# A change to a kernel

A Trainium2 kernel in raw Bass. Each change is traced through the code before it is run; then its result is given, and at the end why.

## The inputs

From the reference program:

~~~python
D_MODEL = 1024
BATCH = 1
SEQ = 256
DEPTH = 1
HEAD_DIM = 64
A_HEADS = 4
B_HEADS = 4
C_HEADS = 8
C_KV_HEADS = 2
A_W = A_HEADS * HEAD_DIM
B_W = B_HEADS * HEAD_DIM
C_QW = C_HEADS * HEAD_DIM
C_KVW = C_KV_HEADS * HEAD_DIM
N_BRANCH = 3
IN_SIZES = (A_W, A_W, A_W, B_W, B_W, B_W, B_HEADS, C_QW, C_KVW, C_KVW, D_MODEL, D_MODEL, D_MODEL)
IN_COLS = sum(IN_SIZES)
MOBA_BLOCK = 256
MOBA_TOPK = 3
Q_BLOCK = 128
WINDOW = 128
NUM_BUCKETS = 32
MAX_DISTANCE = 4096
D_FF = 2816
CONV_WIDTH = 3
EPS = 1e-6
NEG = -1e30
SCALE = HEAD_DIM ** -0.5
MEM_LEN = 256
D_MIX = D_MODEL
D_RWKV = D_MIX // 2
D_CONV = D_MIX - D_RWKV
RWKV_HEAD = 64
RWKV_HEADS = D_RWKV // RWKV_HEAD
CONV_WIDTH_2 = 31
DECAY_LORA = 64
AAA_LORA = 64
MV_LORA = 32
GATE_LORA = 128
XA_HEADS = 4
XA_HEAD_DIM = D_MODEL // XA_HEADS
D_FF_2 = -(-8 * D_MODEL // (3 * 256)) * 256
RMS_EPS = 1e-6
LN_EPS = 1e-5
GN_EPS = 64e-5
DECAY_SCALE = math.exp(-0.5)
N_RWKV_COLS = 3 * D_RWKV + DECAY_LORA + AAA_LORA + GATE_LORA
def setup_inputs(seed=0):
    out = dict(first_inputs(seed))
    for name, value in second_inputs(seed + 1).items():
        if name != "x":
            out[name + "_2"] = value
    return out
def setup_inputs(seed=0):
    import zlib
    import numpy as np
    out = dict(_drawn_inputs(seed))
    spreads = {}
    factors = {'sinks': 3.041, 'conv_b': 2.691, 'conv_ln_b_2': 4.463, 'k_k_2': 7.708, 'lnx_b_2': 5.841}
    for name, (base, spread) in spreads.items():
        noise = np.random.default_rng([zlib.crc32(name.encode()), seed]).standard_normal(out[name].shape)
        drawn = base * np.exp(spread * noise) if base else spread * noise
        out[name] = __import__('jax').numpy.asarray(drawn.astype(out[name].dtype))
    for name, factor in factors.items():
        out[name] = (out[name] * factor).astype(out[name].dtype)
    return out
~~~

## The kernel

This version passes the check below. Parts that the changes do not touch are left out, as marked.

~~~python
import math
from contextlib import ExitStack
import numpy as np
import concourse.bass as bass
from concourse import mybir
F32 = mybir.dt.float32
F32R = mybir.dt.float32r
ALU = mybir.AluOpType
ACT = mybir.ActivationFunctionType
AX = mybir.AxisListType
P = 128
T = 256
# ... lines 13 to 24 left out
CHUNK = 64
# ... lines 26 to 90 left out
LATE_PARTS = (("ident32", 32), ("heads", 32), ("center", P), ("spread", 4 * P))
# ... lines 92 to 117 left out
SEMAPHORES = (
# ... lines 119 to 130 left out
    "lora_in", "lora_ready", "lora_out", "logw_ready", "cum2_ready", "decay_ready", "kk_ready",
# ... lines 132 to 143 left out
        self.engine, self.semaphore, self.count, self.turn, self.per_turn = engine, semaphore, 0, None, 0
# ... lines 145 to 152 left out
def build(nc, x_in, mem_in, weights, fb_w, pairs_vec, vec_in, rows_in, masks_in, late_in, onehot_in, table_in,
          row_small, lora_in, bias_scratch, out):
    with ExitStack() as ctx:
        def sb(name, shape, dt=F32, where=ctx):
            return where.enter_context(nc.sbuf_tensor(name, shape, dt))
        sems = {name: ctx.enter_context(nc.semaphore(name)) for name in SEMAPHORES}
        raw_in = [ctx.enter_context(nc.semaphore(f"raw_in_{s}")) for s in range(RAW)]
        out_freed = [sems["out_freed_0"], sems["out_freed_1"]]
        ps = ctx.enter_context(nc.psum_tensor("ps", [P, 8, 512], F32))
# ... lines 162 to 182 left out
        def m(name):
            at, width = MASKS[name]
            return masks[:, at:at + width]
# ... lines 186 to 224 left out
        wa = xn[:, 1, 0:2 * T].rearrange("p (a n) -> p a n", a=2)
        rs = xn[:, 1, 2 * T:3 * T]
        mg = xn[:, :, :].rearrange("p a n -> p (a n)").rearrange("p (k n) -> p k n", k=KD)
        def mixed_tiles(i):
            if i == IN2["lora"]:
                return (wa[:, 0, :], 12), (wa[:, 1, :], 13)
# ... lines 231 to 234 left out
        lora_w = row_gain[:, :].rearrange("p (a n) -> p a n", a=2)
# ... lines 236 to 246 left out
        def chunk_rows(c):
            return slice(64 * (c % 2), 64 * (c % 2) + 64)
# ... lines 249 to 261 left out
        def banks(b, count):
            return ps[:, b:b + count, :].rearrange("p a n -> p (a n)")
# ... lines 264 to 289 left out
        def _(pool):
# ... lines 291 to 325 left out
            pool.dma_start(lora_w[:, :, :], lora_in).then_inc(sems["lora_in"], 16)
            pool.wait_ge(sems["lora_out"], 3)
# ... lines 328 to 331 left out
        def _(act):
# ... lines 333 to 506 left out
            def mix_base(u, tiles):
                src = unit(u)
                for c, (dst, mu) in enumerate(tiles):
# ... lines 510 to 520 left out
            def lora_sigmoid(j, name, vec_name):
                act.wait_ge(sems["lora_out"], j + 1)
                for t in range(4):
                    A(rt(name, t), banks(2 + 2 * j, 2)[:, t * T:(t + 1) * T], ACT.Sigmoid,
                      bias=vec[:, VEC[vec_name] + t:VEC[vec_name] + t + 1]).then_inc(sems["logw_ready"], 1)
            n0, u0 = FIRST_SLAB["in2"], FIRST_UNIT["in2"]
            for i in range(11):
# ... lines 528 to 533 left out
                if i == 1:
                    wait_unit(u0)
                    A(wa[:, 1, :], wa[:, 1, :], ACT.Sigmoid).then_inc(sems["lora_ready"], 1)
                    A(wa[0:64, 0, :], wa[0:64, 0, :], ACT.Tanh).then_inc(sems["lora_ready"], 1)
                elif i == 3:
                    lora_sigmoid(0, "w", "w0")
                    lora_sigmoid(1, "a", "a0")
                    act.wait_ge(sems["lora_out"], 3)
                    A(rwide("g"), banks(6, 2), ACT.Copy).then_inc(sems["logw_ready"], 1)
# ... lines 543 to 545 left out
                elif i == 6:
# ... lines 547 to 550 left out
                    A(rwide("P"), rwide("P"), ACT.Exp, scale=-DECAY_SCALE).then_inc(sems["decay_ready"], 1)
                    act.wait_ge(sems["kkmax_ready"], 1)
                    A(rs[:, :], rs[:, :], ACT.Sqrt).then_inc(sems["kkrs_ready"], 1)
# ... lines 554 to 557 left out
            def to_token_rows(n, i, b):
                act.wait_ge(sems["tok_ready"], n)
                A(tok[:, i, :, :].rearrange("p a n -> p (a n)"), banks(b, 2), ACT.Copy).then_inc(sems["tok_evac"], 1)
# ... lines 561 to 568 left out
            def memory_until(point):
                while memory_items[0] < MEM_DONE[point]:
                    j = memory_items[0] - 1
                    if j == 2:
                        u = FIRST_UNIT["mem_b"] + 2
                        evacuated(u, A(wa[:, 0, :], unit(u)[:, 0:T], ACT.Sqrt, scale=1.0 / 512, bias=m("ln_eps")))
# ... lines 575 to 581 left out
            A(rwide("Pinv"), banks(6, 2), ACT.Copy).then_inc(sems["mv_evac"], 1)
            for c in range(CHUNKS):
                memory_until(f"r{c}")
                if c > 0:
                    act.wait_ge(sems["y2_mm"], c)
                    for e in range(2):
                        er = slice(64 * e, 64 * e + 64)
# ... lines 589 to 609 left out
            A(rs[:, :], bank(FIRST_UNIT["mem_c"] % 2)[:, 0:T], ACT.Sqrt, scale=1.0 / HD, bias=m("gn_eps"))\
# ... lines 611 to 620 left out
            sumsq("y1", lambda t: banks(4 + 2 * t, 2), acc_tile("out2"))
# ... lines 622 to 668 left out
            sumsq("y3", lambda t: banks(4 + 2 * t, 2), acc_tile("wo2"))
# ... lines 670 to 693 left out
            sumsq("y5", lambda t: banks(4 + 2 * t, 2), acc_tile("down2"))
        @block.vector
        def _(dve):
# ... lines 697 to 824 left out
            for qt, cols in enumerate((slice(0, P), slice(P, 384))):
# ... lines 826 to 886 left out
            def add_acc(name):
                for t in range(TT):
# ... lines 889 to 892 left out
                    V.tensor_tensor(x[:, t, :], x[:, t, :], banks(4 + 2 * t, 2), ALU.add).then_inc(sems["x_ready"], 1)
# ... lines 894 to 973 left out
            def mix_shifted(i):
# ... lines 975 to 977 left out
                for c, (dst, mu) in enumerate(mixed_tiles(i)):
# ... lines 979 to 984 left out
            for i in range(11):
# ... lines 986 to 1004 left out
                        do(V.tensor_tensor_scan(out=rt("P", t), data0=m("scan"), data1=rt("w", t), initial=0.0,
                                                op0=ALU.mult, op1=ALU.add))
# ... lines 1007 to 1017 left out
                elif i == 6:
                    dve.wait_ge(sems["kksum_ready"], 1)
                    V.tensor_scalar(rs[:, :], ps[:, 3, 0:T], 1e-24, None, ALU.max).then_inc(sems["kkmax_ready"], 1)
                elif i == 7:
                    dve.wait_ge(sems["kkrs_ready"], 1)
                    V.reciprocal(rs[:, :], rs[:, :]).then_inc(sems["kkinv_ready"], 1)
# ... lines 1024 to 1026 left out
                    do(V.tensor_copy(pc[:, :, :], r4("P")[:, :, CHUNK - 1:T:CHUNK]))
                elif i == 8:
                    dve.wait_ge(sems["kkb_ready"], 2)
                    do(V.tensor_tensor(rwide("kk"), rwide("kk"), banks(2, 2), ALU.mult))
# ... lines 1031 to 1050 left out
            def masked(i):
                dst, mask = products[i]
                dve.wait_ge(sems["prod1_ready"], i + 1)
                V.tensor_tensor(dst, banks(4 if i else 2, 2).rearrange("p (u n) -> p u n", u=16),
# ... lines 1055 to 1057 left out
            def first_inverse(dst, q, got, mask, signal):
                us = slice(8 * q, 8 * q + 8)
# ... lines 1060 to 1073 left out
            for level in range(1, LEVELS):
                for q in range(2):
                    us = slice(8 * q, 8 * q + 8)
# ... lines 1077 to 1083 left out
                if level == LEVELS - 1:
                    dve.wait_ge(sems["bonus_ready"], 1)
                    V.tensor_tensor(rwide("v"), banks(4, 2), rwide("v"), ALU.mult).then_inc(sems["bonus_evac"], 1)
                    splits(n_b + 2)
                for q in range(2):
                    us = slice(8 * q, 8 * q + 8)
# ... lines 1090 to 1094 left out
                for q in range(2):
                    us = slice(8 * q, 8 * q + 8)
# ... lines 1097 to 1106 left out
            for c in range(CHUNKS):
                rows, mt = chunk_rows(c), c // 2
# ... lines 1109 to 1123 left out
                V.tensor_scalar(u_side[rows, :, :, :].rearrange("p e t n -> p e (t n)"), ps[rows, 4:6, T:2 * T], -1.0, None,
# ... lines 1125 to 1146 left out
                elif c == 1:
                    u = FIRST_UNIT["mem_b"] + 2
                    wait_unit(u)
                    do(V.reciprocal(wa[:, 0, :], wa[:, 0, :]))
                    settle()
                    V.tensor_tensor(cacc[:, :, :], cacc[:, :, :], wa[:, 0, :].unsqueeze(1).broadcast_to([P, 4, T]),
# ... lines 1153 to 1156 left out
            V.tensor_tensor(rwide("w"), rwide("w"), banks(6, 2), ALU.add).then_inc(sems["ysum_ready"], 1)
# ... lines 1158 to 1162 left out
            for half in range(2):
                span = slice(half * 512, half * 512 + 512)
# ... lines 1165 to 1167 left out
            V.reciprocal(rs[:, :], rs[:, :]).then_inc(sems["ginv_ready"], 1)
            splits(n_o + 1)
            for half in range(2):
                span = slice(half * 512, half * 512 + 512)
# ... lines 1172 to 1182 left out
            def add_normed(name, acc, gain):
                dve.wait_ge(sems["row_gain_in"], 16 * (gain + 1))
                for t in range(TT):
                    do(V.scalar_tensor_tensor(out=xn[:, t, :], in0=banks(4 + 2 * t, 2), scalar=inverse_rms(name, t),
# ... lines 1187 to 1254 left out
        def _(pe):
            mm = nc.tensor.matmul
# ... lines 1257 to 1266 left out
            def three(dst, left, right, first, last):
                mm(dst, left[0], right[0], start=first, stop=False)
                mm(dst, left[0], right[1], start=False, stop=False)
                return mm(dst, left[1], right[0], start=False, stop=last)
            def features(n, u, fill, turn=0, tiles=2, between=None):
                bank_free(u, turn)
                hi, lo = slab(n, turn)
                for c in range(tiles):
                    if c and between:
                        between()
                    for k in range(KD):
                        if fill is not None and c == 0:
                            operand(fill, k)
                        w = slice(k * T + c * P, k * T + (c + 1) * P)
# ... lines 1281 to 1296 left out
            def token_products(name, left, ready, then=None):
                n0, count = FIRST_SLAB[name], dict(STAGE_SLABS)[name]
                for i in range(count):
                    hi, lo = slab(n0 + i)
                    ready(i)
                    for t in range(TT):
                        for kk in range(2):
                            k = 2 * i + kk
                            a = [part[:, k, t * P:(t + 1) * P] for part in left]
                            for half in range(2):
                                w = slice(kk * D + half * 512, kk * D + half * 512 + 512)
# ... lines 1308 to 1315 left out
            def token_narrow(n, u, first, width, between=None):
                hi, lo = slab(n)
                at = 0 if width == T else T
                for t in range(TT):
                    if t and between:
                        between()
                    for k in range(KD):
                        w = slice(k * T + first, k * T + first + width)
# ... lines 1324 to 1330 left out
            mm(ps[0:4, 6, 0:BIAS_ROW], table[:, 0:4], onehot[:, 0, :], start=True, stop=True)
            mm(ps[0:8, 7, 0:BIAS_ROW], table[:, 4:12], onehot[:, 1, :], start=True, stop=True)\
# ... lines 1333 to 1343 left out
            def forget_gates():
                pe.wait_ge(sems["fb_split"], 1)
                pe.wait_ge(sems["bias_row_ready"], 2)
                for k in range(KD):
                    w = slice(4 * k, 4 * k + 4)
# ... lines 1349 to 1351 left out
            def forget_sums():
                pe.wait_ge(sems["cum_row_ready"], 1)
                pe.wait_ge(sems["scores_freed"], 2)
                for t in range(TT):
                    last = mm(ps[:, 2, 4 * t:4 * t + 4], forget[:, 3, t * P:(t + 1) * P], ident[0:4, 0:4], start=True,
                              stop=True)
                last.then_inc(sems["cum_ready"], 1)
            def scores(g, after):
# ... lines 1360 to 1362 left out
                for pair in range(2):
                    qtile, ktile = {"A": (pair, 2 + pair), "B": (4 + pair, 6 + pair), "C": (8 + 2 * (g - 2) + pair, 12)}[kind]
                    for qt, cols in enumerate((slice(0, P), slice(P, 384))):
                        for i in range(2):
                            rows = slice(64 * i, 64 * i + 64)
                            last = mm(ps[:, 2 + 2 * pair + i, cols], qkT[rows, qtile, qt * P:(qt + 1) * P],
                                      qkT[rows, ktile, 0:(qt + 1) * P], start=True, stop=True)
# ... lines 1370 to 1378 left out
            def weighted_values(o):
# ... lines 1380 to 1383 left out
                for t, cols in enumerate((slice(0, T), slice(T, 384))):
                    for i in range(2):
                        col = {"A": 128 * pair + 64 * i, "B": 256 + 128 * pair + 64 * i, "C": 512 + 64 * i}[HEAD_GROUPS[g][0]]
                        last = mm(ps[64 * i:64 * i + 64, 6 + o % 2, t * P:T], v_tok[:, t, col:col + 64],
# ... lines 1388 to 1409 left out
            qkv_slab(6)
            qkv_slab(7)
            qkv_slab(8, transposed(1))
            values(1)
            scores(2, u0 + 7)
            def gate_slab(i, between=None):
                n, u = gate_place(i)
                used(features(n, u, None, between=between))
            def project(branch):
                stage, depth = "proj_" + "abc"[branch], (2, 2, 4)[branch]
                n, u, width = FIRST_SLAB[stage], FIRST_UNIT[stage], (D, D, 512)[branch]
                for q in range(4):
                    if q == 0 or branch == 2 and q == 2:
                        hi, lo = slab(n + q // 2)
                    bank_free(u + q)
                    at = q % 2 if branch == 2 else q
                    for c in range(2):
                        for k in range(depth):
                            w = slice(k * width + (2 * at + c) * P, k * width + (2 * at + c + 1) * P)
                            last = three(ps[:, (u + q) % 2, c * T:(c + 1) * T], (hi[:, w], lo[:, w]),
                                         (oT_hi[:, 2 * branch + k, :], oT_lo[:, 2 * branch + k, :]), k == 0, k == depth - 1)
                    used(last) if UNIT_SIGNAL[u + q][0] == "slab_used" else unit_done(last)
            for i in range(3):
                gate_slab(i)
            gate_slab(3, transposed(2))
            values(2)
            scores(3, u0)
            pe.wait_ge(sems["oT_lo_ready"], 2)
            project(0)
            for i in range(4, 7):
                gate_slab(i)
            gate_slab(7, transposed(3))
            values(3)
            pe.wait_ge(sems["oT_lo_ready"], 4)
            project(1)
            for i in range(8, 12):
                gate_slab(i)
            pe.wait_ge(sems["oT_lo_ready"], 8)
            project(2)
            hT = (hT_hi, hT_lo)
            token_products("w_o", hT, lambda i: operand(FILL["merged"], 2 * i + 1))
            transposes("ln2")
            def feed_loop(name, fill):
                n0, u0 = FIRST_SLAB[name], FIRST_UNIT[name]
                for j in range(2):
                    used(features(n0 + j, u0 + j, fill if j == 0 else None))
                with pe.Fori(0, (PAIRS - 1) // 2) as turn:
                    for j in range(2, 6):
                        used(features(n0 + j, u0 + j, None, turn))
            gT = (gT_hi, gT_lo)
            feed_loop("up", FILL["ln2"])
            def down_ready(i):
                if i == 5:
                    for u in (FIRST_UNIT["mem_a"] - 2, FIRST_UNIT["mem_a"] - 1):
                        pe.wait_ge(out_freed[u % 2], u // 2 + 1)
                    transposes("mem")
                pe.wait_ge(sems["g_lo_ready"], i + 1)
            def memory_slab(i):
                n, u = mem_place(i)
                bank_free(u)
                hi, lo = slab(n)
                for c in range(2):
                    for k in range(KD):
                        part = slice(c * P, (c + 1) * P)
                        if i < 4:
                            w = slice(k * T + c * P, k * T + (c + 1) * P)
                            left, right = (hi[:, w], lo[:, w]), (hTm_hi[:, k, :], hTm_lo[:, k, :])
                        else:
                            w = slice(k * T, (k + 1) * T)
                            left, right = (hTm_hi[:, k, part], hTm_lo[:, k, part]), (hi[:, w], lo[:, w])
                        last = three(ps[:, u % 2, c * T:(c + 1) * T], left, right, k == 0, k == KD - 1)
                        if c == 1 and k == KD - 1:
                            used(last)
                        yield
            token_products("down", gT, down_ready)
            operand(FILL["mem"], KD - 1)
            for i in range(MEM_A):
                for _ in memory_slab(i):
                    pass
            transposes("g0")
# ... lines 1490 to 1507 stand in the diff
            def to_tokens(b, name):
                for mt in range(TT):
                    for t in range(4):
                        last = nc.tensor.transpose(ps[:, b + mt, t * P:(t + 1) * P], rt(name, t)[:, mt * P:(mt + 1) * P],
                                                   ident)
                last.then_inc(sems["tok_ready"], 1)
            def convolve():
                pe.wait_ge(sems["taps_ready"], PE_TILES)
                u = FIRST_UNIT["in2"] + IN2["value"][0]
                pe.wait_ge(out_freed[u % 2], u // 2 + 1)
                for t in range(PE_TILES):
                    for r in range(TAPS_PER_GROUP):
                        for i in range(4):
                            for j in range(TAP_GROUPS):
                                tap = TAPS_PER_GROUP * j + r
                                if tap == TAPS:
                                    continue
                                rows = slice(32 * i, 32 * i + 32)
                                last = mm(ps[32 * j:32 * j + 32, 4 + i, t * T:t * T + T], tap_diag[t][rows, tap, :],
                                          glu[rows, t, tap:tap + T], start=(r == 0),
                                          stop=(r == TAPS_PER_GROUP - 1 or tap == TAPS - 1))
                last.then_inc(sems["conv_mm"], 1)
            def conv_totals():
                pe.wait_ge(sems["conv_evac"], 4)
                for i in range(4):
                    last = mm(ps[32 * i:32 * i + 32, 4, :], m("ident32"), partial[:, i, :], start=True, stop=True)
                last.then_inc(sems["conv_sum"], 1)
            n0, u0 = FIRST_SLAB["in2"], FIRST_UNIT["in2"]
            pe.wait_ge(sems["late_in"], 16)
            for i in range(11):
                used(features(n0 + i, u0 + i, FILL["g0"] if i == 0 else None))
                if i == 2:
                    loras()
                elif i == 6:
                    pe.wait_ge(sems["kksq_ready"], 1)
                    head_rows(3, "r", "kksum_ready")
                elif i == 7:
                    pe.wait_ge(sems["logw_ready"], 9)
                    convolve()
                elif i == 8:
                    pe.wait_ge(sems["kkinv_ready"], 1)
                    spread(2, "kkb_ready")
                    conv_totals()
            def pair_products(i):
                left, right = (("beta", "kk"), ("k", "kk"), ("k", "r"), ("beta", "r"))[i]
                for t in range(4):
                    for mt in range(TT):
                        for e in range(2):
                            for half in range(2):
                                rows, cols = slice(64 * e, 64 * e + 64), slice((2 * mt + half) * CHUNK, (2 * mt + half + 1) * CHUNK)
                                at = (2 * t + mt) * CHUNK
                                last = mm(ps[64 * half:64 * half + 64, (4 if i else 2) + e, at:at + CHUNK],
                                          rt(left, t)[rows, cols], rt(right, t)[rows, cols], start=True, stop=True)
                last.then_inc(sems["prod1_ready"], 1)
            def blockwise(b, left, right, into_turned, from_turned, signal):
                for j in range(8):
                    for q in range(2):
                        for r in range(2):
                            rows, to = chunk_rows(r + q * from_turned), chunk_rows(r + q * into_turned)
                            last = mm(ps[to, b + q, j * CHUNK:(j + 1) * CHUNK], left[rows, 8 * q + j, :],
                                      right(rows, 8 * q + j), start=True, stop=True)
                        if j == 7:
                            last.then_inc(sems[signal], 1)
            def stacked(a):
                return lambda rows, u: a[rows, u, :]
            def conv_moment(u, src):
                bank_free(u)
                for t in range(4):
                    last = mm(ps[:, u % 2, 0:T], ones_all, src[:, t, :], start=(t == 0), stop=(t == 3))
                unit_done(last)
            def memory_groups():
                pe.wait_ge(sems["cacc_ready"], PE_TILES)
                pe.wait_ge(sems["conv_dve"], 1)
                conv_moment(u0 + 11, cacc)
                yield
                for j in range(MEM_B):
                    if j == 2:
                        pe.wait_ge(sems["csq_ready"], 1)
                        conv_moment(FIRST_UNIT["mem_b"] + 2, csq)
                        yield
# ... lines 1588 to 1595 left out
            for t in range(4):
                for mt in range(TT):
                    for half in range(2):
                        cols, at = slice((2 * mt + half) * CHUNK, (2 * mt + half + 1) * CHUNK), (2 * t + mt) * CHUNK
                        last = mm(ps[chunk_rows(half + 1), 4, at:at + CHUNK], rt("beta", t)[64:128, cols],
# ... lines 1601 to 1605 left out
            blockwise(2, LT, lambda rows, u: m("ident_st")[rows, :], 0, 0, "l_mm")
# ... lines 1607 to 1609 left out
            for level in range(1, LEVELS):
# ... lines 1611 to 1622 left out
                else:
                    pe.wait_ge(sems["rk_ready"], 1)
                    for t in range(4):
                        last = mm(banks(4, 2)[:, t * T:(t + 1) * T], ones_head, rt("Pprev", t), start=True, stop=True)
# ... lines 1627 to 1638 left out
            for c in range(CHUNKS):
                mt, rows = c // 2, chunk_rows(c)
                for t, e in heads:
                    at = (2 * t + e) * 64
                    last = mm(ps[turned_rows(c, e), 6 + e, (4 * mt + t) * 64:(4 * mt + t + 1) * 64],
                              by_k[rows, 8 * e + 2 * t + mt, :], tok[rows, 0, mt, at:at + 64], start=True, stop=True)
# ... lines 1645 to 1647 left out
            for c in range(CHUNKS):
                mt, rows = c // 2, chunk_rows(c)
                chunk = slice(c * CHUNK, (c + 1) * CHUNK)
                if c > 0:
# ... lines 1652 to 1654 left out
                    for t, e in heads:
                        last = mm(ps[turned_rows(c, e), 2 + e, t * 64:(t + 1) * 64], rt("kk", t)[64 * e:64 * e + 64, chunk],
# ... lines 1657 to 1660 left out
                for t, e in heads:
                    turned = turned_rows(c, e)
                    last = mm(ps[rows, 4 + e, T + t * 64:T + (t + 1) * 64], tt_st[turned, 8 * e + 2 * t + mt, :],
                              r_side[turned, e, t, :], start=True, stop=True)
                last.then_inc(sems["u_mm"], 1)
                if c > 0:
                    for t, e in heads:
                        er = slice(64 * e, 64 * e + 64)
                        last = mm(ps[er, 2 + e, T + t * CHUNK:T + (t + 1) * CHUNK], state[er, c % 2, t, :],
# ... lines 1670 to 1673 left out
                if c < CHUNKS - 1:
                    for t, e in heads:
                        at, er = (2 * t + e) * 64, slice(64 * e, 64 * e + 64)
                        mm(ps[er, 5, t * HD:(t + 1) * HD], tok[rows, 1, mt, at:at + 64], tok[rows, 0, mt, at:at + 64],
                           start=True, stop=False)
                        last = mm(ps[er, 5, t * HD:(t + 1) * HD], tok[rows, 2, mt, at:at + 64], u_side[rows, e, t, :],
                                  start=False, stop=True)
                    last.then_inc(sems["s_mm"], 1)
                for t, e in heads:
                    at, er, u = (2 * t + e) * 64, slice(64 * e, 64 * e + 64), 8 * e + 2 * t + mt
                    dst = banks(6, 2)[er, t * T + c * CHUNK:t * T + (c + 1) * CHUNK]
                    mm(dst, tok[rows, 0, mt, at:at + 64], by_kr[rows, u, :], start=True, stop=False)
                    last = mm(dst, u_side[rows, e, t, :], by_br[rows, u, :], start=False, stop=True)
# ... lines 1687 to 1690 left out
            for t in range(4):
                last = mm(banks(2, 2)[:, t * T:(t + 1) * T], m("center"), rt("w", t), start=True, stop=True)
# ... lines 1693 to 1697 left out
            def out_ready(i):
                if i == 1:
                    pe.wait_ge(sems["ginv_ready"], 1)
                    spread(2, "gb_ready")
# ... lines 1702 to 1710 left out
            def cross_scores(h):
# ... lines 1712 to 1714 left out
                for qt in range(TT):
                    for j in range(2):
                        last = mm(ps[:, 2 + h % 2, qt * T:(qt + 1) * T], q2T[:, 2 * h + j, qt * P:(qt + 1) * P],
# ... lines 1718 to 1726 left out
            def cross_values(h):
                pe.wait_ge(sems["xpT_evac"], h + 1)
                for j in range(2):
                    for mt in range(TT):
                        last = mm(ps[:, CROSS_OUT[h], j * T:(j + 1) * T], vm[:, mt, (2 * h + j) * P:(2 * h + j + 1) * P],
# ... lines 1732 to 1757 left out
def shape_constants():
    j, i = np.arange(P)[:, None], np.arange(P)[None, :]
    same = j // CHUNK == i // CHUNK
# ... lines 1761 to 1770 left out
    parts["spread"] = np.concatenate([j == 32 * t + i // HD for t in range(4)], axis=1)
# ... lines 1772 to 1784 left out
    for kind, allowed in enumerate((dist >= 0, (dist >= 0) & (dist < P))):
        onehot[np.where(allowed, bucket, NUM_BUCKETS), kind, np.arange(BIAS_ROW)] = np.where(allowed, 1.0, NEG)
    return masks, late, onehot
def kernel(**inputs):
# ... lines 1789 to 1793 left out
    def rows(w):
# ... lines 1795 to 1804 left out
    weights = np.concatenate([
        columns(w_in[:, 0:1536]), columns(w_in[:, 2052:2308]), columns(qc), gates[0:4],
        rows(v["w_pa"][0]), gates[4:8], rows(v["w_pb"][0]), gates[8:12], w_pc.transpose(2, 1, 0, 3).reshape(2, P, SLAB), rows(v["w_o"][0]),
        interleaved(up), rows(v["w_down"][0]),
        kv[:MEM_A], in2[[10, 3, 1, 6, 7, 2, 0, 4, 5, 8, 9]], kv[MEM_A:MEM_A + MEM_B], rows(v["w_out_2"][0]),
        kv[MEM_A + MEM_B:], columns(v["wq_2"][0]), rows(v["wo_2"][0]),
        interleaved(gu), rows(v["w_down_2"][0])])
# ... lines 1812 to 1838 left out
~~~

## The check

Each version is built for the chip and then run in the instruction-level simulator with its race detector on. The run must end, and the outputs must be finite and agree with the reference within bounds. A version can fail by a data race, a semaphore race, a deadlock, NaN or inf, wrong values, a read of memory that it has not written, or a refusal by the build. The simulator fills memory that was never written with NaN and refuses most reads of bytes that still belong to an earlier tile.

## Change 1, to the kernel above

~~~diff
--- before.py
+++ after.py
@@ -1490,18 +1490,24 @@
             def loras():
                 pe.wait_ge(sems["lora_in"], 16)
                 pe.wait_ge(sems["lora_ready"], 2)
-                for i, (rows, j) in enumerate(((slice(0, 64), 0), (slice(64, 128), 0), (slice(0, 128), 1))):
-                    for t in range(4):
-                        last = mm(banks(2 + 2 * i, 2)[:, t * T:(t + 1) * T], lora_w[rows, j, t * P:(t + 1) * P],
-                                  wa[rows, j, :], start=True, stop=True)
-                    last.then_inc(sems["lora_out"], 1)
+                def product(i, rows, j, t):
+                    return mm(banks(2 + 2 * i, 2)[:, t * T:(t + 1) * T], lora_w[rows, j, t * P:(t + 1) * P],
+                              wa[rows, j, :], start=True, stop=True)
+                for t in range(4):
+                    last = [product(i, slice(64 * i, 64 * i + 64), 0, t) for i in range(2)]
+                for i in range(2):
+                    last[i].then_inc(sems["lora_out"], 1)
+                for t in range(4):
+                    last = product(2, slice(0, 128), 1, t)
+                last.then_inc(sems["lora_out"], 1)
             def head_rows(b, name, signal):
                 for t in range(4):
                     last = mm(ps[32 * t:32 * t + 32, b, 0:T], m("heads"), rt(name, t), start=True, stop=True)
                 last.then_inc(sems[signal], 1)
             def spread(b, signal):
-                for t in range(4):
-                    last = mm(banks(b, 2)[:, t * T:(t + 1) * T], m("spread")[:, t * P:(t + 1) * P], rs[:, :],
+                for t in (0, 2, 1, 3):
+                    rows = slice(32 * t, 32 * t + 32)
+                    last = mm(banks(b, 2)[:, t * T:(t + 1) * T], m("spread")[rows, t * P:(t + 1) * P], rs[rows, :],
                               start=True, stop=True)
                     if t % 2:
                         last.then_inc(sems[signal], 1)
~~~

### Trace

1. Hunk walk.
   - `loras()`: the tile-outer order of twelve matmuls changes. Products 0 and 1 alternate per `t`. Product 2 follows alone. Touches `lora_w`, `wa`, PSUM banks 2 to 7, and `lora_out`.
   - The increments of products 0 and 1 are attached after the fact, through `last[i].then_inc`.
   - `head_rows` is unchanged.
   - `spread(b, signal)`: order becomes 0, 2, 1, 3. The contraction shrinks from 128 rows to `slice(32 * t, 32 * t + 32)` for both `m("spread")` and `rs`. Touches banks b and b+1, with signals `kkb_ready` and `gb_ready`.

2. Operands of `product`. For i = 0 the rows are 0:64 and j = 0; for i = 1 the rows are 64:128 and j = 0; the third is rows 0:128 with j = 1. These are the three tuples of the old loop, with the same `lora_w` column slices and the same `wa` reads. Outputs are `banks(2 + 2 * i, 2)`: i = 0 uses banks 2 and 3, i = 1 uses 4 and 5, i = 2 uses 6 and 7. Values are unchanged.

3. Does any row tile of the new `loras` meet another in one bank? With T = 256, t = 0 and 1 fall in the first bank of a pair and t = 2 and 3 in the second.
   - First trip: rows 0:64 to bank 2, rows 64:128 to bank 4.
   - Middle trip t = 2: banks 3 and 5.
   - Last trip t = 3: banks 3 and 5.
   - The lower row tile only writes banks 2 and 3, and the upper only 4 and 5. The 128-row product then writes 6 and 7.
   
   No bank is shared by different row tiles, so this closes on the bank numbers.

4. Semaphore `lora_out`. After the loop, `last` holds the t = 3 matmuls of products 0 and 1. Their increments give 1 and 2, and product 2 gives 3. The scalar engine waits `lora_out` at `j + 1`: value 1 for `banks(2, 2)` and value 2 for `banks(4, 2)`. It then waits for 3 before `banks(6, 2)`.
   
   The Trainium skill's TensorE page states that matmuls start and finish in program order, so product 0's t = 3 matmul covers t = 0 to 2. At value 1 the tensor engine may still be in product 1 (bank 5) or product 2 (banks 6 and 7), while the reader is in banks 2 and 3. Pool waits for 3 as before. All increments come from the tensor engine in queue order. The reordering only delays the first signal.

5. Input waits of `loras`: `lora_in` at 16 and `lora_ready` at 2 stay ahead of every product. The scalar engine's Sigmoid on `wa[:, 1, :]` and Tanh on `wa[0:64, 0, :]` are both counted. Rows 64:128 of `wa[:, 0, :]` have the same writer as before, and the read is only moved behind product 0's t = 0 matmul.

6. Values of `spread`. The constant is `j == 32 * t + i // HD` for i in 0 to 127. If HD is 64, the only nonzero rows of block t are 32t and 32t + 1. Those lie in the new slice: t = 0 uses rows 0:32, t = 2 uses 64:96, t = 1 uses 32:64, t = 3 uses 96:128. `head_rows` writes its tile t at partitions 32t to 32t + 31, which matches. The dropped rows multiplied zeros, so the result is the same. Both operands start at the same partition, and starts of 0, 32, 64 and 96 are already used by `convolve`. Operand legality raises nothing.

7. Signals of `spread`. `if t % 2` holds at the third matmul (t = 1) and the fourth (t = 3), giving two increments. At value 1, t = 0, 2 and 1 are done, so bank b is full. At value 2, t = 3 is done and bank b+1 is full. The vector engine's `kkb_ready` wait of 2 is met. The two-half loop around `gb_ready` has its wait lines left out, but a first half at value 1 would need only bank b, which is complete.

8. Who writes each bank in `spread(2, ...)`, and through which row tile?
   - t = 0: row tile at 0, columns 0:256, bank 2.
   - t = 2: row tile at 64, columns 512:768, bank 3.
   - t = 1: row tile at 32, columns 256:512, bank 2.
   - t = 3: row tile at 96, columns 768:1024, bank 3.
   
   Each output spans all 128 partitions, hence all four quadrants. Bank 2 is written by row tiles 0 and 32, and bank 3 by row tiles 64 and 96. Before the change every matmul used all 128 rows, so no two could run beside each other in the array.

9. Does anything hold t = 1 back until t = 0 has finished? The loop has no `wait_ge`. Between them stands only t = 2, on another row tile and another bank. The Trainium skill's TensorE page measures matmuls on distinct row groups as concurrent, starting about 4 ns apart. With 256 columns at 2.4 GHz one streaming pass takes about 107 ns, so t = 1 starts while t = 0 is still writing bank 2. In-order completion does not separate their writes. The alternation keeps neighbours apart, but not the pair two places apart. Similarly t = 3 overlaps t = 2 in bank 3.

10. Is same-engine overlap of this kind harmful with disjoint columns? The Trainium skill's PSUM page says two TensorE writes from different row tiles of one tiling mode into one bank and quadrant raise the collision, and that software must synchronise them. Here the columns are disjoint but the bank and all quadrants are shared, so the suspicion stands.

11. Comparison with neighbouring tiled code. `convolve` gives row tile i its own bank `4 + i`. `scores` and `pair_products` select the bank by the same index as the 64-row tile. `blockwise` sends its two row tiles to different partition halves of a bank. None of these printed cases supplies an ordering that would cover the pair in `spread`. Nothing after the loop helps either, since `kkb_ready` orders only the reader.

12. Weighing. `loras` holds: banks are disjoint per row tile and counts are 1, 2, 3. The values and counts of `spread` hold. The fault is the unordered pair t = 0 and t = 1 in bank 2, first met after slab i = 8 at `spread(2, "kkb_ready")`, and again at `gb_ready`. It is expected to be reported as a PSUM bank conflict. The remaining doubt is whether the detector treats row tiles separated by another matmul as concurrent.

Verdict before the run: it fails with a data race (chance of passing: 27 in 100).

### Result

The version failed with a data race.

~~~text
PsumBankConflict: PSUM bank conflict (core 0): PE WRITE(ps) and the earlier PE WRITE(ps) both use PSUM bank 2, partitions 0-31, and nothing orders them: the earlier instruction is PE instruction #3637 and engine PE is only synchronized with PE instructions through #3340. PSUM collision: two Tensor Engine matmuls from different row tiles (stationary operands at SBUF partitions 0 and 32, tiling mode 32x128) write the same PSUM bank quadrant (partitions 0-127 and 0-127) without ordering. The PE array runs different row tiles of one tiling mode concurrently; on trn2 this is NRT error 1004 (PSUM_COLLISION) at 4 or more fp32 columns per matmul and silently wrong sums at 1-2 columns.
Prior Instruction I-5545 :  PE Matmult wait:S[kkinv_ready]>=1 out=[dt.float32@ps_set+1024:[[4096, 128], [1, 256]]] in=[dt.float32@xn_set+1536:[[2048, 32], [1, 256]], dt.float32@masks_set+1475:[[1987, 32], [1, 128]]] start_tensor_calc=True stop_tensor_calc=True tile_size=(32, 128) tile_position=(0, 0) 
Current Instruction I-5547 :  PE Matmult out=[dt.float32@ps_set+1280:[[4096, 128], [1, 256]]] in=[dt.float32@xn_set+67072:[[2048, 32], [1, 256]], dt.float32@masks_set+65187:[[1987, 32], [1, 128]]] start_tensor_calc=True stop_tensor_calc=True tile_size=(32, 128) tile_position=(32, 0)  update:S[kkb_ready]++1
~~~

## Trying a fix

Steps 8 and 9 found it. The earlier instruction I-5545 is `t = 0` of `spread(2, "kkb_ready")`, stationary partition 0; the current I-5547 is `t = 1`, partition 32. Both write bank 2. The 32-row slice set it off; each bank needs one row tile.

~~~diff
--- before.py
+++ after.py
@@ -1507,5 +1507,5 @@
             def spread(b, signal):
                 for t in (0, 2, 1, 3):
-                    rows = slice(32 * t, 32 * t + 32)
+                    rows = slice(64 * (t // 2), 64 * (t // 2) + 64)
                     last = mm(banks(b, 2)[:, t * T:(t + 1) * T], m("spread")[rows, t * P:(t + 1) * P], rs[rows, :],
                               start=True, stop=True)
~~~

Blocks 0 and 1 now use rows 0:64 and write only bank b; blocks 2 and 3 use rows 64:128 and write only bank b+1. Queue order suffices within each row tile. The nonzero constant rows remain inside their slices, and the two signals keep their meaning. Both calls of `spread` are mended. A later fault hidden by the first stop remains possible but unlikely. Chance of passing: 93 in 100.

The patched version passed the check.

The run confirms that one row tile per bank clears the conflict and keeps values and counts within the check; the patched version was not run on a chip. The patch cures the fault in both calls of `spread`, at bank b and at bank b+1. It gives up the 32-row slices: two row tiles of 64 rows remain instead of four of 32. The cause's "each bank needs one row tile" is too strict, since a wait that orders the two writes would also serve.

## Why change 1 failed

The rule comes from the message and from the Trainium skill's PSUM page: matmuls from different row tiles of one tiling mode must not write one PSUM bank quadrant unordered. Before the change every matmul of `spread` contracted all 128 rows, so one row tile covered all four and queue order sufficed. A chip would be harmed too: the skill page reports error 1004 at 4 or more fp32 columns, and each matmul here has 256.

The trace in hindsight. Steps 8 to 10 decided it: the row tile and bank of each t, no wait between t = 0 and t = 1, and the row-tile rule.

The page gives the row-tile rule by bank and quadrant, not by address. The message bears out that disjoint columns do not help, since the two reported outputs start 256 columns apart and are 256 columns wide.

The doubt in step 12, whether a matmul in between hides the pair, is settled: it does not. Step 6 rested on an HD that is not printed, and step 7 on left-out `gb_ready` waits. The t = 2 and t = 3 pair in bank 3 has the same fault by the code, though the run stopped before reporting it; the patched version lacks it.

To carry over. When a change shortens a matmul's contraction rows, list row tile against PSUM bank and quadrant for every matmul up to a wait that orders the earlier writes before the later ones, not only for neighbours; disjoint columns do not separate two row tiles.
